# A change to a kernel

A Trainium2 kernel in raw Bass. Each change is traced through the code before it is run; then its result is given, and at the end why.

## The inputs

From the reference program:

~~~python
D_MODEL = 1024
BATCH = 1
SEQ = 1024
DEPTH = 2
DEC_BATCH = 8
DEC_SEQ = 1
PAST_LEN = 256
PAGE_SIZE = 128
HA = 4
DA = 128
WA = HA * DA
HB = 4
DKB = 64
DVB = 64
WB = HB * DVB
DC = 256
CONV_W = 31
D_FF = 2816
FFN_CONV_W = 3
Q_BLOCK = 128
RET_CHUNK = 128
ROPE_BASE = 10000.0
EPS = 1e-6
COL_SIZES = (WA, WA, WA, HA, HB * DKB, HB * DKB, WB, WB, DC, DC)
N_IN = sum(COL_SIZES)
kernel_name = 'hybrid_fox_retnet_conformer_decoder_step'
F32 = jnp.float32
_drawn_inputs = setup_inputs
def setup_inputs(seed: int = 0) -> dict:
    key = jax.random.key(seed)
    ks = jax.random.split(key, 32)
    n_pages = PAST_LEN // PAGE_SIZE
    n_used = DEC_BATCH * n_pages
    n_pool = n_used + (n_used + 3) // 4
    perm = jax.random.permutation(ks[0], n_pool)
    page_table = perm[:n_used].reshape(DEC_BATCH, n_pages).astype(jnp.int32)
    def nrm(k, shape, s):
        return jax.random.normal(k, shape, F32) * s
    return {
        'x_prompt': nrm(ks[1], (BATCH, SEQ, D_MODEL), 1.0),
        'x_sample': nrm(ks[2], (DEC_BATCH, DEC_SEQ, D_MODEL), 1.0),
        'cache_k': nrm(ks[3], (DEPTH, n_pool, PAGE_SIZE, HA, DA), 1.0),
        'cache_v': nrm(ks[4], (DEPTH, n_pool, PAGE_SIZE, HA, DA), 1.0),
        'cache_logf': jax.nn.log_sigmoid(4.0 + nrm(ks[5], (DEPTH, n_pool, PAGE_SIZE, HA), 1.0)),
        'state_ret': nrm(ks[6], (DEPTH, DEC_BATCH, HB, DKB, DVB), 0.5),
        'state_conv': nrm(ks[7], (DEPTH, DEC_BATCH, CONV_W - 1, DC), 1.0),
        'state_ffn_conv': nrm(ks[8], (DEPTH, DEC_BATCH, FFN_CONV_W - 1, 2 * D_FF), 1.0),
        'page_table': page_table,
        'c_prompt': nrm(ks[9], (BATCH, D_MODEL), 1.0),
        'c_sample': nrm(ks[10], (DEC_BATCH, D_MODEL), 1.0),
        'ada_w': nrm(ks[11], (DEPTH, D_MODEL, 6 * D_MODEL), 0.5 * D_MODEL ** -0.5),
        'ada_b': nrm(ks[12], (DEPTH, 6 * D_MODEL), 0.02),
        'norms': 1.0 + nrm(ks[13], (DEPTH, 4, D_MODEL), 0.1),
        'w_in': nrm(ks[14], (DEPTH, D_MODEL, N_IN), D_MODEL ** -0.5),
        'b_f': 4.0 + nrm(ks[15], (DEPTH, HA), 0.5),
        'ret_gn_g': 1.0 + nrm(ks[16], (DEPTH, WB), 0.1),
        'conv_w': nrm(ks[17], (DEPTH, CONV_W, DC), CONV_W ** -0.5),
        'conv_b': nrm(ks[18], (DEPTH, DC), 0.02),
        'conv_ln_g': 1.0 + nrm(ks[19], (DEPTH, DC), 0.1),
        'conv_ln_b': nrm(ks[20], (DEPTH, DC), 0.02),
        'w_o': nrm(ks[21], (DEPTH, D_MODEL, D_MODEL), D_MODEL ** -0.5),
        'ffn_up': nrm(ks[22], (DEPTH, D_MODEL, 2 * D_FF), D_MODEL ** -0.5),
        'ffn_conv_w': nrm(ks[23], (DEPTH, FFN_CONV_W, 2 * D_FF), FFN_CONV_W ** -0.5),
        'ffn_conv_b': nrm(ks[24], (DEPTH, 2 * D_FF), 0.02),
        'ffn_down': nrm(ks[25], (DEPTH, D_FF, D_MODEL), D_FF ** -0.5),
    }
def setup_inputs(seed=0):
    import zlib
    import numpy as np
    out = dict(_drawn_inputs(seed))
    spreads = {}
    factors = {'cache_logf': 3.351, 'conv_b': 4.886, 'conv_ln_b': 8.0, 'ffn_conv_b': 5.34}
    for name, (base, spread) in spreads.items():
        noise = np.random.default_rng([zlib.crc32(name.encode()), seed]).standard_normal(out[name].shape)
        drawn = base * np.exp(spread * noise) if base else spread * noise
        out[name] = __import__('jax').numpy.asarray(drawn.astype(out[name].dtype))
    for name, factor in factors.items():
        out[name] = (out[name] * factor).astype(out[name].dtype)
    return out
~~~

## The kernel

This version passes the check below. Parts that the changes do not touch are left out, as marked.

~~~python
from contextlib import ExitStack
import numpy as np
import concourse.bass as bass
from concourse import mybir
F32 = mybir.dt.float32
F32R = mybir.dt.float32r
BF16 = mybir.dt.bfloat16
I32 = mybir.dt.int32
ALU = mybir.AluOpType
ACT = mybir.ActivationFunctionType
AX_X = mybir.AxisListType.X
P = 128
D_MODEL, TP, S, DEPTH = 1024, 1024, 8, 2
NT = TP + S
KD = D_MODEL // P
HA, DA, HB, DB, DC = 4, 128, 4, 64, 256
# ... lines 17 to 19 left out
FT = D_FF // P
PAST, PAGE = 256, 128
NPG = PAST // PAGE
EPS = 1e-6
NC8 = TP // P
TC = NC8 + 1
# ... lines 26 to 29 left out
A_SCALE = DA ** -0.5
# ... lines 31 to 35 left out
HALVES = ((0, 512), (512, 1024))
# ... lines 37 to 47 left out
        at, n = CONST[name]
# ... lines 49 to 67 left out
    half = DB // 2
# ... lines 69 to 82 left out
        self.e, self.sem, self.n = e, sem, 0
# ... lines 84 to 105 left out
    last = None
# ... lines 107 to 120 left out
def const(k, name):
    at, n = CONST[name]
    return k.consts[:, at:at + n]
def bc(ap, axis, n):
    shape = list(ap.shape)
    shape.insert(axis, n)
    return ap.unsqueeze(axis).to_broadcast(shape)
def block_entry(k):
    nc, d = k.nc, k.dram
    with ExitStack() as ctx:
        sb = lambda n, s, t=F32: ctx.enter_context(nc.sbuf_tensor(k.tag + n, s, t))
        ps = lambda n, s, t=F32: ctx.enter_context(nc.psum_tensor(k.tag + n, s, t))
        sem = lambda n: ctx.enter_context(nc.semaphore(n))
# ... lines 134 to 138 left out
        loaded, const_loaded, turned, moved, csilu, cturned, zeroed = (
# ... lines 140 to 157 left out
            dve.tensor_copy(k.ident_bf[:, :], const(k, "ident"))
# ... lines 159 to 173 left out
        def _(pe):
            ident = const(k, "ident")
# ... lines 176 to 194 left out
V_ADA, V_NORM, V_CB, V_LG, V_LB, V_GN = 0, 48, 80, 82, 84, 86
def block_modulation(k, L):
# ... lines 197 to 201 left out
    with ExitStack() as ctx:
        sb = lambda n, s, t=F32: ctx.enter_context(nc.sbuf_tensor(k.tag + n, s, t))
# ... lines 204 to 207 left out
        sq = [sb(f"msq{i}", [P, NT]) for i in range(3)]
# ... lines 209 to 215 left out
        (product_done, row_ready, turned, added, c_ready, rows_loaded, rows_turned, scaled, summed, sums_ready, link_v) = (
            k.sem(n) for n in ("product_done", "row_ready", "turned", "added", "c_ready", "rows_loaded", "rows_turned", "scaled",
                               "summed", "sums_ready", "link_v"))
# ... lines 219 to 222 left out
        row = lambda a: a.rearrange("(r p) -> r p", p=P)
# ... lines 224 to 238 left out
        def _(pe):
            def turn(b):
# ... lines 241 to 322 left out
        last = pe.matmul(st[0:w, c:c + 1], tile[:, c * P:c * P + w], const(k, "ones")[:, 0:1],
                         start=(first and c == 0), stop=final, skip_group_check=True)
# ... lines 325 to 333 left out
    return dve.tensor_tensor(diag[:, :, :], bc(const(k, "ident"), 1, TC), bc(k.inv[:, :], 2, P), ALU.mult)
# ... lines 335 to 337 left out
        last = pe.matmul(rb[:, OFF + a:OFF + b], const(k, "ones"), flat[:, a:b], start=True, stop=True)
    return last
POOL_LOWS = (0, 2, 4, 6)
class Normed:
# ... lines 342 to 360 left out
    def on_act(self, act):
# ... lines 362 to 364 left out
        for kk in range(KD):
            act.wait_ge(self.h_scaled, kk + 1)
            ht, hi, bias = self.h[kk % 3], k.h_hi[:, kk, 0:TP], k.mod[:, self.shift, kk, 0:1]
# ... lines 368 to 403 left out
def block_project(k, L):
    nc, d = k.nc, k.dram
    tiles = [COL_CA + DC, COL_CA, COL_CA + DC + P, COL_CA + P] + [COL_BQ + P * j for j in range(6)]
    with ExitStack() as ctx:
        sb = lambda n, s, t=F32: ctx.enter_context(nc.sbuf_tensor(k.tag + n, s, t))
# ... lines 409 to 422 left out
        normed = Normed(k, slot[0], [u[:, 0, 0:TP], u[:, 1, 0:TP], swap[:, 0:TP]], hs, 0, 1)
        diag_ready, rb_ready = k.sem("diag_ready"), k.sem("rb_ready")
# ... lines 425 to 500 left out
        def _(pe):
            ident = const(k, "ident")
# ... lines 503 to 560 left out
        def _(act):
# ... lines 562 to 569 left out
            for i in range(nt):
# ... lines 571 to 597 left out
                elif 4 <= i < 8:
# ... lines 599 to 605 left out
                    for quad in range(4):
                        src = 32 * (quad ^ 1)
# ... lines 608 to 615 left out
        def _(dve):
# ... lines 617 to 666 left out
            for part, row, plus in ((2, 1, 0.0), (4, 2, 1.0), (5, 3, 0.0)):
                mod_gain(k, dve, part, row, plus).then_inc(k.quiet, 1)
PASS = ((0, 344), (344, 688), (688, NT))
NORM_COLS = ((0, 384), (384, 768), (768, NT))
N_TILES = 3 * HA + 2
N_PASS = 3 * N_TILES
ROW_AT = (0, 1, 0, 3, 0, 0, 0, 0)
ST = 400
def block_mixer(k, L):
    nc, d = k.nc, k.dram
    with ExitStack() as ctx:
        sb = lambda n, s, t=F32: ctx.enter_context(nc.sbuf_tensor(k.tag + n, s, t))
        ps = lambda n, s: ctx.enter_context(nc.psum_tensor(k.tag + n, s, F32))
        arena = k.x[:, :, :].rearrange("p a b -> p (a b)")
        q, kf = ([arena[:, NT * (2 * n + i):NT * (2 * n + i) + NT] for i in range(2)] for n in range(2))
        vf, bias = arena[:, 4 * NT:5 * NT], arena[:, 5 * NT:5 * NT + TP]
# ... lines 683 to 698 stand in the diff
        gv, gy, gt = (sb(n, [P, TC * (HB + 1)]) for n in ("gv", "gy", "gt"))
        dense = [ps(f"dense{i}", [P, BANK]) for i in range(2)]
# ... lines 701 to 709 stand in the diff
             "state_loaded", "turned", "scored", "kz_done", "kv_moved", "att_done", "qxi_done", "ready", "up_ready",
             "state_done", "moved", "pre_link", "cum_ready", "qk_ready", "vst_ready", "samp_ready", "samp_link", "samp_read",
# ... lines 712 to 718 stand in the diff
        N_POOL = d["cache_k"].shape[1]
        (lf_loaded, e_ready, b_ready, lg_ready, qk_ready2, rows_ready, rows_link, neg_ready, exp_done, prob_ready, pt_ready) = (
            k.sem("p_" + n) for n in ("lf_loaded", "e_ready", "b_ready", "lg_ready", "qk_ready", "rows_ready", "rows_link", "neg_ready",
                                      "exp_done", "prob_ready", "pt_ready"))
        R = S * HA
# ... lines 724 to 730 stand in the diff
        LAST = N_PASS + 4
        def column(n):
            if n >= 3 * HA:
                return COL_BQ + P * (6 + n - 3 * HA)
            return (2 * HA * DA, 0, HA * DA)[n % 3] + DA * (n // 3)
        def phase(p):
            h, at = divmod(p - 9, 9)
            return (h, at) if p >= 9 and h < HA else (HA, p - 9 - 9 * HA) if p >= 9 else (-1, at)
# ... lines 739 to 743 left out
        def _(sp):
            def load(n):
                if n >= 3:
                    sp.wait_ge(lo_done, n - 2)
                src = w_in[:, :, column(n):column(n) + P] if n < N_TILES else w_o[:, :, P * (n - N_TILES):P * (n - N_TILES) + P]
# ... lines 749 to 751 left out
            def load_keys(h):
                if h == 0:
                    sp.wait_ge(tapped, 2 * CONV_W - TAPS_EARLY)
                elif h < 3:
                    sp.wait_ge(prod_done, 2 * h)
                else:
                    sp.wait_ge(scored, NC8 * 3)
                    sp.wait_ge(turned, 9)
                    sp.wait_ge(new_done, 9)
                for n in range(S * NPG):
                    sp.dma_start(pages[h][:, n % NPG, DA * (n // NPG):DA * (n // NPG) + DA],
                                 d["cache_k"][L, bass.ds(page(n), 1), :, h, :].rearrange("o p n -> p (o n)")).then_inc(k_loaded[h % 2], 16)
            def store(h):
                sp.wait_ge(tok_moved, 3 * h + 3)
                for name, src in (("k_prompt", k_tok), ("v_prompt", v_tok[h % 2])):
# ... lines 767 to 773 stand in the diff
                    "s h d e -> (h d) s e")).then_inc(state_loaded, 16)
            load(2)
# ... lines 776 to 812 left out
        def _(pe):
            ident, ones, pair = (const(k, n) for n in ("ident", "ones", "pair"))
# ... lines 815 to 863 left out
            def back(c):
                b = c % 2
                pe.wait_ge(kv_moved, c + 1)
                pe.wait_ge(att_done, c + 1)
                pe.wait_ge(qxi_done, c + 1)
                pe.wait_ge(state_done, c + 1)
                if c == 0:
                    pe.wait_ge(samp_read, 2)
                    pe.wait_ge(cum_read, 1)
                else:
                    pe.wait_ge(r_moved, c)
                for hh in range(2):
                    for hp in range(2):
                        pe.matmul(o_bank[64 * hp:64 * hp + 64, P * hh:P * hh + P], vt[b][:, P * hh + 64 * hp:P * hh + 64 * hp + 64],
# ... lines 878 to 883 left out
                for hh in range(2):
                    for hp in range(2):
                        cols = slice(P * hh + 64 * hp, P * hh + 64 * hp + 64)
                        last = pe.matmul(x_bank[64 * hp:64 * hp + 64, 64 * hh:64 * hh + 64], kz[b][:, cols], vt[b][:, cols],
                                         start=True, stop=True)
                last.then_inc(up_ready, 1)
            def turn_blocks(src):
# ... lines 891 to 905 stand in the diff
                else:
                    pe.wait_ge(p_moved, NC8 * h)
                pe.wait_ge(evac, 9 * h + 3)
                turn_blocks(vf)
            def turn_keys(h):
                pe.wait_ge(tok_moved, 3 * h + 1)
                pe.wait_ge(evac, 9 * h + 9)
                turn_blocks(kf[h % 2])
                if h == 0:
# ... lines 915 to 926 stand in the diff
                pe.matmul(sc[:, a0 + n - P:a0 + n], k.ident_bf[:, :], k.mask_bf[:, :], start=True, stop=False, skip_group_check=True)
                for a, b in HALVES:
                    if a < n:
                        last = pe.matmul(sc[:, a0 + a:a0 + min(b, n)], q[h % 2][:, P * i:P * i + P], kf[h % 2][:, a:min(b, n)],
                                         start=(b < n), stop=True, skip_group_check=True)
                last.then_inc(scored, 1)
            def turn_probs(h, i):
                pe.wait_ge(normed, NC8 * h + i + 1)
                if i < 2:
                    pe.wait_ge(tok_moved, 3 * h + 2)
                else:
                    pe.wait_ge(p_moved, NC8 * h + (i - 1 if i < 4 else i))
                for c in range(i + 1):
                    to = score_cols(i)[0] + P * c
                    last = pe.transpose(turn[:, to:to + P], prob[i % 2][:, P * c:P * c + P], ident)
                last.then_inc(p_turned, 1)
            def values(h, i):
# ... lines 944 to 956 stand in the diff
                    row = P * (ROW_AT[i] + c)
                    last = pe.matmul(o_bank[:, at:at + P], v_tok[h % 2][:, P * c:P * c + P], prob_t[:, row:row + P],
                                     start=(c == 0), stop=(c == i))
                last.then_inc(o_ready, 1)
            def attention(h, at):
                if at == 0:
# ... lines 963 to 969 stand in the diff
                elif at == 1:
                    scores(h, 0)
                    scores(h, 1)
                    turn_keys(h)
                elif at == 2:
# ... lines 975 to 991 left out
                elif at == 6:
                    values(h, 4)
                    turn_probs(h, 5)
                    scores(h, 7)
# ... lines 996 to 1017 stand in the diff
                if n == 0:
                    pe.wait_ge(state_done, 1 + NC8)
# ... lines 1020 to 1044 left out
            def norm_rows(n):
                pe.wait_ge(g_diag, n + 1)
                a, b = NORM_COLS[n % 3]
                if n < 6:
                    for hp in range(2):
                        last = pe.matmul(x_bank[64 * hp:64 * hp + 64, 0:b - a], ones[:, 0:64], gdiag[hp][:, 0:b - a], start=True,
                                         stop=True)
                else:
                    last = pe.matmul(x_bank[:, 0:b - a], ones, gdiag[n % 2][:, 0:b - a], start=True, stop=True)
# ... lines 1054 to 1060 stand in the diff
                    pe.matmul(out, const(k, "after"), lf[:, :, pg, :], start=True, stop=False)
                    for later in range(pg + 1, NPG):
                        pe.matmul(out, ones, lf[:, :, later, :], start=False, stop=False)
                    last = pe.matmul(out, ones, e_new, start=False, stop=True)
# ... lines 1065 to 1072 left out
            def sample_probs():
# ... lines 1074 to 1076 left out
                pe.matmul(x_bank[:, 2 * R:3 * R], ones[0:R, :], dnew, start=True, stop=True).then_inc(pt_ready, 1)
            for p in range(LAST):
                if p < N_PASS:
                    dense_pass(p)
                h, at = phase(p)
                if p == 0:
                    samples()
                if 2 <= p <= 9:
# ... lines 1085 to 1090 stand in the diff
                    norm_sums(p - 12)
                if 11 <= p < 20:
# ... lines 1093 to 1100 stand in the diff
                    sample_rows()
                if p == 42:
                    sample_probs()
        @block.scalar
        def _(act):
            def high(n):
# ... lines 1107 to 1109 left out
                act.activation(k.w_hi[n % 2][:, :, :], k.w_raw[n % 2][:, :, :], ACT.Copy).then_inc(hi_done, 1)
            def move_pass(p):
# ... lines 1112 to 1118 left out
                if h >= 1 and t == 0:
                    if p % 3 == 0:
                        act.wait_ge(new_done, 3 * h)
                    act.wait_ge(turned, 3 * h - 2 if p % 3 < 2 else 3 * h)
                if h >= 2 and t == 1 and p % 3 == 0:
                    act.wait_ge(scored, NC8 * (h - 1))
                dst = (vf, q[h % 2], kf[h % 2])[t]
                act.activation(dst[:, a:b], out, ACT.Copy).then_inc(evac, 1)
            def ret_values(c):
                act.wait_ge(kz_done, c + 1)
# ... lines 1129 to 1135 stand in the diff
                               ACT.Copy).then_inc(r_moved, 1)
            def exp(h, i):
                act.wait_ge(neg, NC8 * h + i + 1)
                n = width(i)
                act.activation(prob[i % 2][:, 0:n], prob[i % 2][:, 0:n], ACT.Exp, scale=A_SCALE, bias=nb[:, i % 2:i % 2 + 1],
                               accum_out=rs[:, i % 2:i % 2 + 1]).then_inc(expd, 1)
            def move_probs(h, i):
                act.wait_ge(p_turned, NC8 * h + i + 1)
                act.wait_ge(o_ready, NC8 * h + (0 if i < 2 else 2 if i < 4 else i))
                a, n, row = score_cols(i)[0], width(i), P * ROW_AT[i]
                act.activation(prob_t[:, row:row + n], turn[:, a:a + n], ACT.Copy).then_inc(p_moved, 1)
            def attention(h, at):
# ... lines 1148 to 1155 stand in the diff
                elif at == 1:
                    act.wait_ge(turned, 3 * h + 2)
                    act.wait_ge(stored, 64 * h)
                    act.activation(k_tok, turn[:, :], ACT.Copy).then_inc(tok_moved, 1)
# ... lines 1160 to 1167 stand in the diff
                    for i in ((2, 3) if at == 2 else (4,)):
                        exp(h, i)
                else:
                    if at >= 5:
# ... lines 1172 to 1177 stand in the diff
                    act.wait_ge(g_centred, n + 1)
                    if n >= 2:
                        act.wait_ge(g_sq_used, n - 1)
                    act.activation(sq[n % 2][:, 0:b - a], qr[:, n // 3, a:b], ACT.Square).then_inc(g_sq, 1)
                else:
                    act.wait_ge(g_sq_used, n)
                    act.wait_ge(g_centred, n + 1)
                    for i in range(2):
                        act.activation(sq[i][:, 0:b - a], k.cat[:, 6 + i, a:b], ACT.Square).then_inc(g_sq, 1)
            high(1)
            for p in range(LAST):
# ... lines 1189 to 1196 left out
                    ret_values(p - 1)
                if 2 <= p <= 9:
# ... lines 1199 to 1204 stand in the diff
                    act.wait_ge(neg_ready, 1)
                    act.activation(rows, rows, ACT.Exp, bias=one[:, 1:2], accum_out=one[:, 2:3]).then_inc(exp_done, 1)
                if p == 33:
                    for j in range(2):
                        act.wait_ge(g_scaled, 11 + j)
                        act.activation(k.cat[:, 6 + j, :], k.cat[:, 6 + j, :], ACT.Silu, scale=k.vecs[:, 0, V_LG + j:V_LG + j + 1],
                                       bias=k.vecs[:, 0, V_LB + j:V_LB + j + 1]).then_inc(k.quiet, 1)
        @block.vector
        def _(dve):
# ... lines 1214 to 1217 left out
            def samples_in():
                dve.tensor_tensor(sq3(0), qs, ks, ALU.mult).then_inc(qk_ready, 1)
                for hh in range(2):
                    op = dve.tensor_tensor(vst[:, S * hh:S * hh + S, :], bc(const(k, "stack"), 1, S), bc(vs[:, hh, :], 2, DB), ALU.mult)
                    op.then_inc(k.quiet, 1) if hh == 0 else op.then_inc(vst_ready, 1)
# ... lines 1223 to 1229 stand in the diff
                    dve.tensor_tensor(vst[:, S * hh:S * hh + S, :], sc[:, 512 * hh:512 * hh + 512].rearrange(
                        "p (s e) -> p s e", s=S), bc(ks[:, hh, :], 2, DB), ALU.mult).then_inc(samp_link, 1)
                for hh in range(2):
                    dve.scalar_tensor_tensor(qr[:, hh, TP:NT], o_bank[:, S * hh:S * hh + S], const(k, "gone")[:, hh:hh + 1],
                                             small[:, 1, S * hh:S * hh + S], ALU.mult, ALU.add).then_inc(samp_read, 1)
                dve.wait_ge(samp_link, 3)
                for hh in range(2):
                    dve.scalar_tensor_tensor(s0[:, hh, :, :], s0[:, hh, :, :], const(k, "gone")[:, hh:hh + 1],
                                             vst[:, S * hh:S * hh + S, :], ALU.mult, ALU.add).then_inc(samp_link, 1)
            def prepare(c):
                b = c % 2
# ... lines 1241 to 1247 stand in the diff
                                  ALU.mult).then_inc(qxi_done, 1)
                dve.wait_ge(r_scored, c + 1)
                dve.tensor_tensor(att[b][:, :, :], sc[:, :].rearrange("p (a b) -> p a b", a=2)[:, :, 0:256],
                                  decay.rearrange("p (a b) -> p a b", a=2), ALU.mult).then_inc(att_done, 1)
            def update(c):
                dve.wait_ge(up_ready, c + 1)
                for hh in range(2):
                    op = dve.scalar_tensor_tensor(state[:, hh, :], state[:, hh, :], const(k, "gchunk")[:, hh:hh + 1],
# ... lines 1256 to 1275 stand in the diff
                if i >= 2:
                    dve.wait_ge(p_turned, g - 1)
                elif h >= 1:
                    dve.wait_ge(p_turned, NC8 * h)
                dve.tensor_tensor_reduce(out=prob[i % 2][:, 0:n], in0=sc[:, a:b], in1=bias[:, 0:n], scale=1.0,
                                         scalar=-3e38, op0=ALU.add, op1=ALU.max, accum_out=mx[:, i % 2:i % 2 + 1]).then_inc(top, 1)
                dve.wait_ge(top, g + 1)
                dve.tensor_scalar(nb[:, i % 2:i % 2 + 1], mx[:, i % 2:i % 2 + 1], -A_SCALE, None, ALU.mult).then_inc(neg, 1)
            def normalize(h, i):
                g, n = NC8 * h + i, width(i)
                dve.wait_ge(expd, g + 1)
                dve.reciprocal(rr[:, i % 2:i % 2 + 1], rs[:, i % 2:i % 2 + 1]).then_inc(summed, 1)
                dve.wait_ge(summed, g + 1)
                dve.tensor_scalar(prob[i % 2][:, 0:n], prob[i % 2][:, 0:n], rr[:, i % 2:i % 2 + 1], None, ALU.mult).then_inc(normed, 1)
# ... lines 1290 to 1313 left out
            def row_diag(n):
# ... lines 1315 to 1318 left out
                for hp in range(2 if n < 6 else 1):
                    if n < 6:
                        row = gy[:, 0:TC * HB].rearrange("p (c h) -> p c h", h=HB)[:, c0:c0 + blocks, 2 * (n // 3) + hp]
                    else:
                        row = gy[:, TC * HB + c0:TC * HB + c0 + blocks]
                    op = dve.tensor_tensor(gdiag[hp if n < 6 else n % 2][:, 0:P * blocks].rearrange("p (c n) -> p c n", n=P),
                                           bc(const(k, "ident"), 1, blocks), bc(row, 2, P), ALU.mult)
                    op.then_inc(k.quiet, 1) if n < 6 and hp == 0 else op.then_inc(g_diag, 1)
            def apply_rows(n):
                dve.wait_ge(g_rows, n + 1)
                a, b = NORM_COLS[n % 3]
                if n < 6:
                    dve.tensor_tensor(kr[:, n // 3, a:b], qr[:, n // 3, a:b], x_bank[:, 0:b - a], ALU.mult).then_inc(g_scaled, 1)
                else:
                    for i in range(2):
# ... lines 1334 to 1349 stand in the diff
            link = Link(dve, rows_link)
            def sample_terms():
                dve.tensor_tensor(e_new, bc(const(k, "ident")[:, P - S:P], 2, HA), bc(k.logf[:, 8 * HA:9 * HA], 1, S), ALU.mult).then_inc(e_ready, 1)
                dve.wait_ge(new_done, 3 * HA)
                dve.tensor_tensor(qk, k.q_new[:, :, :].rearrange("p h s -> p s h"), k.k_new[:, :, :].rearrange("p h s -> p s h"),
                                  ALU.mult).then_inc(qk_ready2, 1)
            def sample_logits():
                dve.wait_ge(b_ready, 1)
                dve.wait_ge(lg_done, 2 * HA)
                flat = k.lg[:, :, :, :].rearrange("p g s h -> p (g s h)")
                dve.scalar_tensor_tensor(flat, flat, A_SCALE, x_bank[:, 0:NPG * R], ALU.mult, ALU.add).then_inc(lg_ready, 1)
# ... lines 1361 to 1366 left out
            def sample_normalize():
# ... lines 1368 to 1371 left out
                dve.tensor_scalar(dnew, const(k, "ident")[0:R, 0:R], rows[:, PAST:PAST + 1], None, ALU.mult).then_inc(prob_ready, 1)
            def sample_turned():
                dve.wait_ge(pt_ready, 1)
                dve.tensor_copy(k.lg[:, :, :, :].rearrange("p g s h -> p (g s h)"), x_bank[:, 0:NPG * R]).then_inc(k.quiet, 1)
                v_new = k.v_new[:, :, :].rearrange("p h s -> p s h")
                dve.tensor_tensor(v_new, v_new, x_bank[:, 2 * R:3 * R].rearrange("p (s h) -> p s h", h=HA), ALU.mult).then_inc(k.quiet, 1)
# ... lines 1378 to 1382 left out
            clink = Link(dve, tapped)
            for p in range(LAST):
                h, at = phase(p)
                if p == 0:
# ... lines 1387 to 1392 stand in the diff
                    update(p - 2)
                if p >= 9:
# ... lines 1395 to 1405 left out
                    inverse()
                if 23 <= p < 32:
# ... lines 1408 to 1419 stand in the diff
                if p == 39:
                    sample_logits()
                if p == 40:
                    sample_top()
                if p == 41:
                    sample_normalize()
                if p == 42:
# ... lines 1427 to 1434 stand in the diff
HALF_PARTS = (((0, 512),), ((0, 260), (260, 520)))
OUT_SLOT = 2 * BANK
# ... lines 1437 to 1486 left out
    last = None
# ... lines 1488 to 1495 left out
class HalfJoin:
# ... lines 1497 to 1513 left out
            last = pe.matmul(self.st[0:w, c:c + 1], tile[:, c * P:c * P + w], const(self.k, "ones")[:, 0:1], start=True, stop=True,
                             skip_group_check=True)
# ... lines 1516 to 1530 left out
            link(dve.tensor_tensor(self.diag[:, 4 * P:4 * P + S].unsqueeze(1), const(k, "ident")[:, 0:S].unsqueeze(1),
                                   bc(self.y[:, 4:5], 2, S), ALU.mult))
        dve.tensor_tensor(self.diag[:, 0:4 * P].rearrange("p (a b) -> p a b", b=P), bc(const(k, "ident"), 1, 4),
                          bc(self.y[:, 0:4], 2, P), ALU.mult).then_inc(self.diag_ready, 1)
# ... lines 1535 to 1603 left out
    def act_norm(self, act):
# ... lines 1605 to 1608 left out
        for kk in range(KD):
            act.wait_ge(self.h_scaled, kk + 1)
            ht, hi, bias = self.ring[kk % 3][:, 0:512], k.h_hi[:, kk, self.cols], k.mod[:, shift, kk, 0:1]
# ... lines 1612 to 1620 left out
def block_tail(k, L):
    nc, d = k.nc, k.dram
    with ExitStack() as ctx:
        sb = lambda n, s, t=F32: ctx.enter_context(nc.sbuf_tensor(k.tag + n, s, t))
# ... lines 1625 to 1644 left out
        v_loaded, pt_moved, v_summed, orow_ready, turned, cat_done, samp_hi, samp_lo, x_back = (k.sem(n) for n in (
# ... lines 1646 to 1710 left out
        def _(pe):
            ident = const(k, "ident")
# ... lines 1713 to 1724 left out
            def sample_values(n):
# ... lines 1726 to 1728 left out
                s, pg = divmod(n, NPG)
# ... lines 1730 to 1866 left out
        def _(act):
# ... lines 1868 to 1920 left out
            def read_out(hf, i, half):
# ... lines 1922 to 1941 left out
                act.activation(t_ab[half][:, 0:w], raw[half][:, 2:2 + w], ACT.Identity, scale=vec[:, 3, c:c + 1],
                               bias=vec[:, 3, c + 2 * FT:c + 2 * FT + 1]).then_inc(tapped, 1)
# ... lines 1944 to 2134 left out
def block_exit(k):
    nc, d = k.nc, k.dram
    with ExitStack() as ctx:
        sb = lambda n, s, t=F32: ctx.enter_context(nc.sbuf_tensor(k.tag + n, s, t))
        ps = lambda n, s, t=F32: ctx.enter_context(nc.psum_tensor(k.tag + n, s, t))
        sem = lambda n: ctx.enter_context(nc.semaphore(n))
        yrow = sb("yrow", [P, TC, D_MODEL])
        bank = [ps(f"ybank{i}", [P, 512]) for i in range(2)]
        turned, moved, stored = sem("y_turned"), [sem("y_moved_dve"), sem("y_moved_act")], sem("y_stored")
# ... lines 2144 to 2146 left out
        def _(pe):
            for n, (c, half) in enumerate(steps):
# ... lines 2149 to 2151 left out
                for j in range(4):
                    src = k.x[:, 4 * half + j, P * c:P * c + w]
# ... lines 2154 to 2164 left out
        def _(act):
            for n in range(1, len(steps), 2):
# ... lines 2167 to 2169 left out
                act.activation(yrow[0:w, c, 512:1024], bank[1][0:w, :], ACT.Copy).then_inc(moved[1], 1)
        @block.sync
        def _(sp):
            for c in range(TC):
                sp.wait_ge(moved[0], c + 1)
                sp.wait_ge(moved[1], c + 1)
                if c < NC8:
                    sp.dma_start(d["y_prompt"][0, P * c:P * c + P, :], yrow[:, c, :]).then_inc(stored, 16)
                else:
                    sp.dma_start(d["y_sample"][:, 0, :], yrow[0:S, c, :]).then_inc(stored, 16)
            sp.wait_ge(stored, 16 * TC)
def trunk(nc, dram):
    k = K()
    k.nc, k.dram, k.tag = nc, dram, ""
    with ExitStack() as ctx:
# ... lines 2185 to 2190 stand in the diff
        k.pages = sb("pages", [1, S * NPG], I32)
        k.cT = sb("cT", [P, KD, 9])
# ... lines 2193 to 2196 left out
        k.ncum = sb("ncum", [P, NC8 * HA])
        k.q_new, k.k_new, k.v_new = (sb(n, [P, HA, S]) for n in ("q_new", "k_new", "v_new"))
# ... lines 2199 to 2210 left out
        k.sem = signal
# ... lines 2212 to 2218 left out
        for L in range(DEPTH):
# ... lines 2220 to 2225 left out
            with ExitStack() as wide:
                k.h_hi, k.h_lo = (wide.enter_context(nc.sbuf_tensor(k.tag + n, [P, KD, NT], F32R)) for n in ("h_hi", "h_lo"))
# ... lines 2228 to 2230 left out
            with ExitStack() as wide:
                k.h_hi, k.h_lo = (wide.enter_context(nc.sbuf_tensor(k.tag + n, [P, KD, NT], F32R)) for n in ("g_hi", "g_lo"))
# ... lines 2233 to 2265 left out
~~~

## The check

Each version is built for the chip and then run in the instruction-level simulator with its race detector on. The run must end, and the outputs must be finite and agree with the reference within bounds. A version can fail by a data race, a semaphore race, a deadlock, NaN or inf, wrong values, a read of memory that it has not written, or a refusal by the build. The simulator fills memory that was never written with NaN and refuses most reads of bytes that still belong to an earlier tile.

## Change 1, to the kernel above

~~~diff
--- before.py
+++ after.py
@@ -683,16 +683,18 @@
         k_tok, prob_t = (arena[:, 5 * NT + TP * n:5 * NT + TP * n + TP] for n in (1, 2))
         v_tok = [sb(f"v_tok{i}", [P, TP]) for i in range(2)]
         prob = [sb(f"prob{i}", [P, TP]) for i in range(2)]
-        kv_new = sb("kv_new", [S, 2, P])
+        new_rows = sb("new_rows", [S, 3, P])
         mx, nb, rs, rr = (sb(n, [P, 2]) for n in ("mx", "nb", "rs", "rr"))
         state = sb("state", [P, 2, DB])
-        kz, vt = ([sb(f"{n}{i}", [P, 2 * P]) for i in range(2)] for n in ("kz", "vt"))
+        kzvt = sb("kzvt", [P, S * DA])
+        kz, vt = ([kzvt[:, 2 * P * (2 * n + i):2 * P * (2 * n + i) + 2 * P] for i in range(2)] for n in range(2))
+        q_all = kzvt
         both_att = sb("att", [P, 2, 2, 2 * P])
         att = [both_att[:, i, :, :] for i in range(2)]
         prod = both_att[:, :, :, :].rearrange("p a b c -> p a (b c)")
         qxi = [sb(f"qxi{i}", [P, 2, P]) for i in range(2)]
         small = sb("small", [P, 2, 2 * S])
-        pre = sb("pre", [P, NC8 * HA])
+        pre = kzvt[:, 0:NC8 * HA]
         s0 = prob[0][:, :].rearrange("p (a s e) -> p a s e", a=2, s=S)
         vst = prob[1][:, :].rearrange("p (a e) -> p a e", e=DB)
         sq, gdiag = ([sb(f"{n}{i}", [P, 3 * P]) for i in range(2)] for n in ("gsq", "gdiag"))
@@ -701,9 +703,9 @@
         sc, turn, o_bank, x_bank = ps("sc", [P, 2 * BANK]), ps("turn", [P, 2 * BANK]), ps("o_bank", [P, BANK]), ps("x_bank", [P, BANK])
         loaded = [k.sem("m_loaded0"), k.sem("m_loaded1")]
         hi_done, lo_done, pass_done, evac = (k.sem("m_" + n) for n in ("hi_done", "lo_done", "pass_done", "evac"))
-        (turned, tok_moved, new_done, diag_ready, bias_ready, bias_moved, scored, top, neg, expd, summed, normed, p_turned,
+        (turned, tok_moved, new_done, bias_turned, bias_moved, bias_held, bias_loaded, scored, top, neg, expd, summed, normed, p_turned,
          p_moved, o_ready, o_moved, stored) = (k.sem("a_" + n) for n in (
-             "turned", "tok_moved", "new_done", "diag_ready", "bias_ready", "bias_moved", "scored", "top", "neg", "expd",
+             "turned", "tok_moved", "new_done", "bias_turned", "bias_moved", "bias_held", "bias_loaded", "scored", "top", "neg", "expd",
              "summed", "normed", "p_turned", "p_moved", "o_ready", "o_moved", "stored"))
         (state_loaded, r_turned, r_scored, kz_done, kv_moved, att_done, qxi_done, r_ready, up_ready, state_done, r_moved,
          pre_link, cum_ready, qk_ready, vst_ready, samp_ready, samp_link, samp_read, cum_read, ret_stored) = (k.sem("r_" + n) for n in (
@@ -712,7 +714,7 @@
              "cum_read", "stored"))
         g_ready, g_centred, g_sq, g_sums, g_sq_used, g_link, g_diag, g_rows, g_scaled, gate_done = (k.sem("g_" + n) for n in (
             "ready", "centred", "sq", "sums", "sq_used", "link", "diag", "rows", "scaled", "gate_done"))
-        tapped, q_spread, prod_done, lg_done = (k.sem(n) for n in ("tapped", "q_spread", "prod_done", "lg_done"))
+        tapped, q_held, q_loaded, prod_done, lg_done = (k.sem(n) for n in ("tapped", "q_held", "q_loaded", "prod_done", "lg_done"))
         pages = [k.cat[:, 4:6, 0:S * DA]] * 3 + [arena[:, 0:4 * NT].rearrange("p (a b) -> p a b", b=NT)[:, 0:4:2, 0:S * DA]]
         k_loaded = [k.sem(f"k_loaded{i}") for i in range(2)]
         w_o = d["w_o"][L].rearrange("(k p) n -> p k n", p=P)
@@ -724,7 +726,9 @@
         lf = sq[0][:, 0:NPG * R].rearrange("p (s g h) -> p s g h", s=S, g=NPG)
         e_new, qk = (sq[1][:, R * i:R * i + R].rearrange("p (s h) -> p s h", h=HA) for i in range(2))
         rows, dnew, one = gdiag[0][0:R, 0:PAST + 1], gdiag[1][0:R, 0:R], gdiag[1][0:R, R:R + 4]
-        SPREADS = {14: (0, 0), 20: (0, 1), 23: (1, 0), 29: (1, 1), 32: (2, 0), 33: (2, 1), 37: (3, 0), 38: (3, 1)}
+        bias_rows = sq[0][0:HA * NC8, 0:P]
+        Q_LOADS = {12: 0, 21: 1, 30: 2, 34: 3}
+        PRODUCTS = {14: (0, 0), 20: (0, 1), 23: (1, 0), 29: (1, 1), 32: (2, 0), 33: (2, 1), 37: (3, 0), 38: (3, 1)}
         qr, kr, vr = k.q_ret, k.k_ret, k.v_ret
         block = ctx.enter_context(nc.Block())
         w_in = d["w_in"][L].rearrange("(k p) n -> p k n", p=P)
@@ -767,7 +771,7 @@
                     sp.dma_start(d[name][L, 0, :, h, :].rearrange("(c p) n -> p c n", p=P),
                                  src[:, :].rearrange("p (c n) -> p c n", n=P)).then_inc(stored, 16)
                 for n, name in enumerate(("k_sample", "v_sample")):
-                    sp.dma_start(d[name][L, :, 0, h, :], kv_new[:, n, :]).then_inc(stored, 16)
+                    sp.dma_start(d[name][L, :, 0, h, :], new_rows[:, n, :]).then_inc(stored, 16)
             load(1)
             for hh in range(2):
                 sp.dma_start(s0[:, hh, :, :], d["state_ret"][L, :, 2 * hh:2 * hh + 2].rearrange(
@@ -891,15 +895,9 @@
                 for c in range(NC8):
                     last = pe.transpose(turn[:, P * c:P * c + P], src[:, P * c:P * c + P], ident)
                 last.then_inc(turned, 1)
-            def spread_bias(h):
-                pe.wait_ge(diag_ready, h + 1)
-                if h == 0:
-                    pe.wait_ge(att_done, NC8)
-                else:
-                    pe.wait_ge(top, NC8 * h)
-                for a, b in HALVES:
-                    last = pe.matmul(sc[:, a:b], ones, bias[:, a:b], start=True, stop=True)
-                last.then_inc(bias_ready, 1)
+            def turn_bias():
+                pe.wait_ge(cum_read, 1)
+                pe.matmul(x_bank[0:HA * NC8, P:2 * P], k.ncum[:, :], ident, start=True, stop=True).then_inc(bias_turned, 1)
             def turn_values(h):
                 if h == 0:
                     pe.wait_ge(kv_moved, NC8)
@@ -915,12 +913,14 @@
                     pe.wait_ge(r_moved, NC8)
                 else:
                     pe.wait_ge(o_moved, NC8 * h)
-                for n, src in enumerate((kf[h % 2], vf)):
+                for n, src in enumerate((kf[h % 2], vf, q[h % 2])):
                     last = pe.matmul(o_bank[0:S, P * n:P * n + P], src[:, TP:NT], ident, start=True, stop=True)
                 last.then_inc(turned, 1)
             def scores(h, i):
-                if i == 0:
-                    pe.wait_ge(bias_moved, h + 1)
+                if i == 0 and h == 0:
+                    pe.wait_ge(att_done, NC8)
+                elif i == 0:
+                    pe.wait_ge(top, NC8 * h)
                 elif i >= 2:
                     pe.wait_ge(top, NC8 * h + (i - 1 if i < 4 else i))
                 a0, n = score_cols(i)[0], width(i)
@@ -944,13 +944,9 @@
                 pe.wait_ge(p_moved, NC8 * h + i + 1)
                 if i < 4:
                     pe.wait_ge(tok_moved, 3 * h + 3)
-                    if i == 0 and h in (1, 2):
-                        pe.wait_ge(prod_done, 2 * h)
                     if i == 2:
                         pe.wait_ge(o_moved, NC8 * h + 2)
                 else:
-                    if i == 4 and h < 2:
-                        pe.wait_ge(prod_done, 2 * h + 1)
                     pe.wait_ge(o_moved, NC8 * h + i)
                 at = P * (i % 4)
                 for c in range(i + 1):
@@ -963,7 +959,6 @@
                     if h >= 1:
                         values(h - 1, 7)
                     if h < HA:
-                        spread_bias(h)
                         turn_values(h)
                 elif h == HA:
                     return
@@ -996,22 +991,6 @@
                 else:
                     values(h, at - 2)
                     turn_probs(h, at - 1)
-            def spread_query(p):
-                h, half = SPREADS[p]
-                ph, at = phase(p)
-                pe.wait_ge(new_done, 3 * h + 2)
-                if h >= 2:
-                    pe.wait_ge(g_scaled, 12)
-                    pe.wait_ge(prod_done, 2 * h + half)
-                elif at == 2:
-                    pe.wait_ge(tok_moved, 3 * ph + 3)
-                else:
-                    pe.wait_ge(o_moved, NC8 * ph + 4)
-                for j in range(4):
-                    s = 4 * half + j
-                    last = pe.matmul((x_bank if h >= 2 else o_bank)[:, P * j:P * j + P], k.q_new[:, h, s:s + 1].to_broadcast([P, P]), ident,
-                                     start=True, stop=True)
-                last.then_inc(q_spread, 1)
             def norm_mean(n):
                 if n == 6:
                     pe.wait_ge(tapped, 2 * CONV_W - TAPS_EARLY)
@@ -1054,7 +1033,7 @@
                 last.then_inc(g_rows, 1)
             def sample_bias():
                 pe.wait_ge(e_ready, 1)
-                pe.wait_ge(prod_done, 2 * HA)
+                pe.wait_ge(g_scaled, 12)
                 pe.wait_ge(lf_loaded, 16 * S * NPG)
                 for pg in range(NPG):
                     out = x_bank[:, R * pg:R * pg + R]
@@ -1085,6 +1064,8 @@
                     back(p - 2)
                 if 1 <= p <= 8:
                     front(p - 1)
+                if p == 1:
+                    turn_bias()
                 if p >= 9:
                     attention(h, at)
                 if 12 <= p < 21:
@@ -1093,8 +1074,6 @@
                     norm_mean(p - 11)
                 if 23 <= p < 32:
                     norm_rows(p - 23)
-                if p in SPREADS:
-                    spread_query(p)
                 if p == 39:
                     sample_bias()
                 if p == 40:
@@ -1129,7 +1108,7 @@
                 if c >= 2:
                     act.wait_ge(up_ready, c - 1)
                 at = BANK * (c % 2) + 256
-                act.activation(vt[c % 2][:, :], turn[:, at:at + 256], ACT.Copy).then_inc(kv_moved, 1)
+                act.activation(vt[c % 2], turn[:, at:at + 256], ACT.Copy).then_inc(kv_moved, 1)
             def ret_out(c):
                 act.wait_ge(r_ready, c + 1)
                 act.activation(qr[:, :, P * c:P * c + P], o_bank[:, 0:256].rearrange("p (a b) -> p a b", a=2),
@@ -1148,8 +1127,6 @@
                 if h == HA:
                     return
                 if at == 0:
-                    act.wait_ge(bias_ready, h + 1)
-                    act.activation(bias, sc[:, :], ACT.Copy).then_inc(bias_moved, 1)
                     act.wait_ge(turned, 3 * h + 1)
                     act.wait_ge(o_ready, NC8 * h)
                     act.activation(v_tok[h % 2][:, :], turn[:, :], ACT.Copy).then_inc(tok_moved, 1)
@@ -1160,8 +1137,12 @@
                     exp(h, 0)
                     exp(h, 1)
                     act.wait_ge(turned, 3 * h + 3)
-                    act.activation(kv_new[:, :, :], o_bank[0:S, 0:2 * P].rearrange("p (a n) -> p a n", a=2),
+                    if h >= 1:
+                        act.wait_ge(q_held, 16 * h)
+                    act.activation(new_rows[:, :, :], o_bank[0:S, 0:3 * P].rearrange("p (a n) -> p a n", a=3),
                                    ACT.Copy).then_inc(tok_moved, 1)
+                    act.wait_ge(tok_moved, 3 * h + 3)
+                    act.dma_start(k.q_hold[L, h], new_rows[:, 2, :]).then_inc(q_held, 16)
                 elif at <= 3:
                     move_probs(h, 2 * at - 4)
                     move_probs(h, 2 * at - 3)
@@ -1172,6 +1153,24 @@
                         move_probs(h, at - 1)
                     if at <= 6:
                         exp(h, at + 1)
+                    if at == 7 and h < HA - 1:
+                        load_bias(h + 1)
+            def hold_bias():
+                act.wait_ge(bias_moved, 1)
+                act.dma_start(k.bias_hold[L].rearrange("h (c n) -> (h c) n", n=P), bias_rows).then_inc(bias_held, 16)
+            def load_bias(h):
+                if h == 0:
+                    act.wait_ge(bias_held, 16)
+                else:
+                    act.wait_ge(top, NC8 * h)
+                act.dma_start(bias, k.bias_hold[L, h:h + 1].to_broadcast([P, TP])).then_inc(bias_loaded, 16)
+            def load_query(h):
+                act.wait_ge(q_held, 16 * (h + 1))
+                if h == 0:
+                    act.wait_ge(up_ready, NC8)
+                else:
+                    act.wait_ge(prod_done, 2 * h)
+                act.dma_start(q_all[:, :], k.q_hold[L, h:h + 1].rearrange("o s n -> o (s n)").to_broadcast([P, S * DA])).then_inc(q_loaded, 16)
             def squares(n):
                 a, b = NORM_COLS[n % 3]
                 if n < 6:
@@ -1199,6 +1198,12 @@
                     ret_out(p - 2)
                 if p >= 9 and not (p < N_PASS and at == 0 and h < HA and h >= 1):
                     attention(h, at)
+                if p == 2:
+                    hold_bias()
+                if p == 4:
+                    load_bias(0)
+                if p in Q_LOADS:
+                    load_query(Q_LOADS[p])
                 if 11 <= p < 20:
                     squares(p - 11)
                 if p == 41:
@@ -1223,7 +1228,9 @@
                 dve.memset(state[:, :, :], 0.0).then_inc(state_done, 1)
             def samples_out():
                 dve.wait_ge(cum_ready, 1)
-                dve.tensor_scalar(k.ncum[:, :], x_bank[:, 0:NC8 * HA], -1.0 / A_SCALE, None, ALU.mult).then_inc(cum_read, 1)
+                dve.tensor_scalar(k.ncum[:, :].rearrange("p (h c) -> p h c", h=HA),
+                                  x_bank[:, 0:NC8 * HA].rearrange("p (c h) -> p h c", h=HA), -1.0 / A_SCALE, None,
+                                  ALU.mult).then_inc(cum_read, 1)
                 dve.wait_ge(samp_ready, 1)
                 slink(dve.tensor_tensor(sq3(1), turn[:, BANK:BANK + 2 * S].rearrange("p (a s) -> p a s", a=2), vs, ALU.mult))
                 for hh in range(2):
@@ -1241,7 +1248,7 @@
                 dve.wait_ge(r_turned, c + 1)
                 if c >= 2:
                     dve.wait_ge(up_ready, c - 1)
-                dve.tensor_tensor(kz[b][:, :].rearrange("p (h e) -> p h e", h=HB),
+                dve.tensor_tensor(kz[b].rearrange("p (h e) -> p h e", h=HB),
                                   turn[:, BANK * b:BANK * b + 256].rearrange("p (h e) -> p h e", h=HB), bc(zeta, 2, DB),
                                   ALU.mult).then_inc(kz_done, 1)
                 dve.tensor_tensor(qxi[b][:, :, :], qr[:, :, P * c:P * c + P], xi.rearrange("p (a b) -> p a b", a=2),
@@ -1256,20 +1263,17 @@
                                                   x_bank[:, 64 * hh:64 * hh + 64], ALU.mult, ALU.add)
                     op.then_inc(k.quiet, 1) if hh == 0 else op.then_inc(state_done, 1)
                 dve.wait_ge(state_done, c + 2)
+            def move_bias():
+                dve.wait_ge(bias_turned, 1)
+                dve.tensor_copy(bias_rows, x_bank[0:HA * NC8, P:2 * P]).then_inc(bias_moved, 1)
             def new_token(h, t):
                 dve.wait_ge(evac, 9 * h + 3 * t + 3)
                 src, dst = ((vf, k.v_new), (q[h % 2], k.q_new), (kf[h % 2], k.k_new))[t]
                 dve.tensor_copy(dst[:, h, :], src[:, TP:NT]).then_inc(new_done, 1)
-            def bias_diag(h):
-                if h == 0:
-                    dve.wait_ge(cum_read, 1)
-                row = k.ncum[:, h:NC8 * HA:HA]
-                dve.tensor_tensor(bias.rearrange("p (c n) -> p c n", n=P), bc(const(k, "ident"), 1, NC8), bc(row, 2, P),
-                                  ALU.mult).then_inc(diag_ready, 1)
             def top_of(h, i):
                 g, n, (a, b) = NC8 * h + i, width(i), score_cols(i)
                 if i == 0:
-                    dve.wait_ge(bias_moved, h + 1)
+                    dve.wait_ge(bias_loaded, 16 * (h + 1))
                     if h == 0:
                         dve.wait_ge(ret_stored, 32)
                 dve.wait_ge(scored, g + 1)
@@ -1334,16 +1338,16 @@
                         op = dve.tensor_tensor(k.cat[:, 6 + i, a:b], k.cat[:, 6 + i, a:b], x_bank[:, 0:b - a], ALU.mult)
                         op.then_inc(g_scaled, 1)
             def multiply(p):
-                h, half = SPREADS[p]
+                h, half = PRODUCTS[p]
                 if half == 0:
                     dve.wait_ge(k_loaded[h % 2], 16 * S * NPG * (h // 2 + 1))
                 if 2 * h + half >= 1:
                     dve.wait_ge(lg_done, 2 * h + half)
-                dve.wait_ge(q_spread, 2 * h + half + 1)
-                dve.tensor_tensor(prod, pages[h][:, :, 512 * half:512 * half + 512], bc((x_bank if h >= 2 else o_bank)[:, :], 1, NPG),
+                dve.wait_ge(q_loaded, 16 * (h + 1))
+                dve.tensor_tensor(prod, pages[h][:, :, 512 * half:512 * half + 512], bc(q_all[:, 512 * half:512 * half + 512], 1, NPG),
                                   ALU.mult).then_inc(prod_done, 1)
             def reduce(p):
-                h, half = SPREADS[p]
+                h, half = PRODUCTS[p]
                 dve.wait_ge(prod_done, 2 * h + half + 1)
                 dve.tensor_reduce(k.lg[:, :, 4 * half:4 * half + 4, h], prod.rearrange("p g (s n) -> p g s n", n=DA), AX_X,
                                   ALU.add).then_inc(lg_done, 1)
@@ -1387,6 +1391,8 @@
                     samples_out()
                 if 1 <= p <= 8:
                     prepare(p - 1)
+                if p == 1:
+                    move_bias()
                 if 1 <= p <= 2 * CONV_W - TAPS_EARLY:
                     clink(conv_tap(k, dve, TAPS_EARLY + p - 1))
                 if 2 <= p <= 9:
@@ -1408,12 +1414,12 @@
                     apply_rows(p - 23)
                 if 22 <= p < 31:
                     row_diag(p - 22)
-                if p in SPREADS:
+                if p in PRODUCTS:
                     multiply(p)
                 if p >= 9:
                     for i in tops:
                         normalize(h, i)
-                if p in SPREADS:
+                if p in PRODUCTS:
                     reduce(p)
                 if p == 38:
                     sample_terms()
@@ -1427,8 +1433,6 @@
                     sample_turned()
                 if p % 3 == 2 and p < 9 * HA:
                     new_token(p // 9, p % 9 // 3)
-                if p % 9 == 8 and p // 9 < HA:
-                    bias_diag(p // 9)
                 if p in (39, 42):
                     gate((p - 39) // 3)
 HALF_AT, HALF_W, HALF_BASE, HALF_TILES = (0, 512), (512, 520), (0, 252), (4, 5)
@@ -2185,6 +2189,8 @@
         sb = lambda n, s, t=F32: ctx.enter_context(nc.sbuf_tensor(k.tag + n, s, t))
         k.x = sb("x_res", [P, KD, NT])
         k.x_hold = nc.dram_tensor("x_hold", (P, KD * NT), F32).ap()
+        k.bias_hold = nc.dram_tensor("bias_hold", (DEPTH, HA, TP), F32).ap()
+        k.q_hold = nc.dram_tensor("q_hold", (DEPTH, HA, S, DA), F32).ap()
         k.cat = sb("cat", [P, KD, NT])
         k.consts = sb("consts", [P, N_CONST])
         k.ident_bf, k.mask_bf = sb("ident_bf", [P, P], BF16), sb("mask_bf", [P, P], BF16)
~~~

### Trace

1. The diff, hunk by hunk.
 - Buffers: `kv_new` becomes `new_rows` [S, 3, P]. `kz`, `vt`, `pre` and `q_all` become views of `kzvt` [P, 1024].
 - Semaphores: `diag_ready`, `bias_ready` and `q_spread` go. `bias_turned`, `bias_held`, `bias_loaded`, `q_held` and `q_loaded` come; `bias_moved` gets a new meaning.
 - Tables: `bias_rows` is a view of `sq[0]`. `SPREADS` is renamed `PRODUCTS`. `Q_LOADS = {12: 0, 21: 1, 30: 2, 34: 3}` is new.
 - SP: sample stores read `new_rows`.
 - PE: `spread_bias` and `spread_query` go. `turn_bias` writes `x_bank[0:32, 128:256]`. `turn_keys` writes a third block, `o_bank[0:8, 256:384]`. `scores`, `values` and `sample_bias` change waits.
 - ACT: the bias copy goes. A store into `q_hold`, and `hold_bias`, `load_bias` and `load_query`, are added.
 - DVE: `ncum` is laid out (h c). `bias_diag` goes and `move_bias` is added. `multiply` reads `q_all`.
 - trunk: DRAM `bias_hold` and `q_hold` are added.

2. Does sharing `kzvt` overwrite anything live? `kz` takes columns 0:256 and 256:512; `vt` takes 512:768 and 768:1024. `pre` takes 0:32, inside `kz[0]`. The DVE waits `cum_ready` in `samples_out()` at p = 0, before `prepare(0)` writes `kz[0]` at p = 1. The cumulative matmul has therefore read `pre` by then. `load_query(0)` waits `up_ready, NC8`, which comes from the last PE reads of `kz` and `vt`. Later loads wait `prod_done, 2 * h`, so both halves of the previous head have been multiplied. The overlap is ordered.

3. Bias values. `turn_bias` gives out[m, n] = ncum[n, m] with m = 8h + c. `hold_bias` stores 32 rows as "(h c) n", so row h of `bias_hold` has ncum for (h, c) at column 128c + n. The old diagonal and ones product put the same value in that column. The broadcast to 128 partitions agrees. Other readers of `k.ncum`, if any, are in lines left out.

4. `bias` reuse. `load_bias(0)` at p = 4 waits `bias_held, 16`. For head h + 1 it runs at at = 7 and waits `top, NC8 * (h + 1)`: 8, 16, 24. `exp(h, 7)` ran on ACT at at = 6 and itself needed `neg` for that row, so this wait can be met. `top_of(h, 0)` waits 16, 32, 48, 64 on `bias_loaded`, with one DMA in flight at a time. The full multiple of 16 means landed data. `bias_rows` is free before `squares` at p = 11, because ACT already waited for `bias_held` at p = 4.

5. Removed waits. `scores(h, 0)` used to be held by `bias_moved`, with `spread_bias` carrying `att_done` or `top`. It now waits `att_done, 8` for h = 0 and `top, 8h` later, so `sc` is free of its old readers. The `prod_done` waits in `values` protected spread data in `o_bank`, which nothing puts there now. `sample_bias` waits `g_scaled, 12`, the count that `apply_rows` ends on: six for n < 6, two for each of three later trips.

6. `x_bank` around p = 1. `turn_bias` waits `cum_read`, so it follows the DVE read of the bank. `move_bias` then reads `x_bank[0:32, 128:256]` on the DVE, after `prepare(0)`. At p = 2 PE runs `back(0)`, which writes `x_bank` columns 0:128. Is that after `move_bias`? `back(0)` waits `kv_moved` 1, `att_done` 1, `qxi_done` 1, `state_done` 1, `samp_read` 2 and `cum_read` 1. The DVE increments among these all come from `samples_in`, `samples_out` or `prepare(0)`, ahead of `move_bias`. No printed wait names `bias_moved` on PE. The columns differ, but the Trainium skill's PSUM page says two engines in one bank and quadrant collide even at disjoint columns. `dense_pass(2)` stands between on PE and probably gives the copy time to finish, but its lines are left out and time is not order. This stays open as a possible bank conflict.

7. Query rows. `turn_keys` waits `evac, 9 * h + 9`, which covers `q[h % 2]`. The `o_bank` block ends at 384 of 512 columns. ACT copies it with `new_rows`, after `stored, 64 * h` and `q_held, 16 * h`, so the old stores have finished reading. Then it waits `tok_moved, 3 * h + 3` and issues the DMA into `k.q_hold[L, h]`. `values(h, 0)` waits for the same `tok_moved`. Memory order is sound here.

8. When is `q_held` raised? Its only increment is in ACT's `attention(h, 1)`. `phase` uses `divmod(p - 9, 9)`, so at = 1 falls at p = 10, 19, 28 and 37 for heads 0 to 3.
 - p = 12: `load_query(0)` waits 16, raised at p = 10.
 - p = 21: `load_query(1)` waits 32, raised at p = 19. It also needs `prod_done` 2, from products at 14 and 20.
 - p = 30: `load_query(2)` waits 48, raised at p = 28. It needs `prod_done` 4, from products at 23 and 29.
 - p = 34: `load_query(3)` runs `act.wait_ge(q_held, 64)`. Only three stores have been issued, so the value stops at 48. The fourth store is at p = 37, later in ACT's own stream.

9. Could another path bring the fourth store earlier? At p = 34, `phase` gives (2, 7), so the ACT loop calls `attention(2, 7)`, not head 3. The special case that moves attention concerns only at = 0. The old code served head 3 at p = 37 from `k.q_new`, whose head-3 query is written by `new_token(3, 1)` at p = 32. The new path needs `turn_keys(3)` at p = 37 instead. `q_held` is a new name, so unprinted unchanged lines cannot increment it. Could the semaphore be carried over or reset in ACT's favour? `q_held` comes from `k.sem` like its neighbours, and the waits 16, 32 and 48 are written as counts from zero; nothing printed adds to it.

10. Consequence. ACT blocks at p = 34 for ever. It makes no later `evac` or `expd` increments, so PE and DVE stop behind it. `multiply` at p = 37 would also wait `q_loaded, 64`, which cannot come. This holds on every schedule, already in layer 0.

11. Weighing. The missing order in step 6 comes earlier in the program but depends on timing, or on how the detector treats disjoint columns of one bank. The wait in step 8 is a self-wait on one in-order engine and cannot be met. The forecast is a deadlock: ACT waits at `load_query(3)` for a store that it would itself issue three passes later.

Verdict before the run: it deadlocks (chance of passing: 2 in 100).

### Result

The version failed with a data race.

~~~text
PsumBankConflict: PSUM bank conflict (core 0): PE WRITE(L0/x_bank) and the earlier DVE READ(L0/x_bank) both use PSUM bank 7, partitions 0-31, and nothing orders them: the earlier instruction is DVE instruction #163 and engine PE is only synchronized with DVE instructions through #162.
Prior Instruction I-5985 : DVE TensorCopy wait:S[signal11]>=1 out=[dt.float32@L0/gsq0_set:[[384, 32], [1, 128]]] in=[dt.float32@L0/x_bank_set+128:[[512, 32], [1, 128]]]  update:S[signal12]++1
Current Instruction I-3607 :  PE Matmult out=[dt.float32@L0/x_bank_set:[[512, 64], [1, 64]]] in=[dt.float32@L0/kzvt_set+512:[[1024, 128], [1, 64]], dt.float32@L0/kzvt_set:[[1024, 128], [1, 64]]] start_tensor_calc=True stop_tensor_calc=True tile_size=(128, 64) tile_position=(0, 0) 
~~~

## Trying a fix

Step 6 found this: DVE #163 is `move_bias` reading `L0/x_bank` at +128, and PE's matmul is `back(0)` writing it, synchronized only through #162. `back(0)` needs `bias_moved`. Step 8's unreachable `q_held` count of 64 stands behind it, so head 3's load moves to pass 37.

~~~diff
--- before.py
+++ after.py
@@ -728,5 +728,5 @@
         rows, dnew, one = gdiag[0][0:R, 0:PAST + 1], gdiag[1][0:R, 0:R], gdiag[1][0:R, R:R + 4]
         bias_rows = sq[0][0:HA * NC8, 0:P]
-        Q_LOADS = {12: 0, 21: 1, 30: 2, 34: 3}
+        Q_LOADS = {12: 0, 21: 1, 30: 2, 37: 3}
         PRODUCTS = {14: (0, 0), 20: (0, 1), 23: (1, 0), 29: (1, 1), 32: (2, 0), 33: (2, 1), 37: (3, 0), 38: (3, 1)}
         qr, kr, vr = k.q_ret, k.k_ret, k.v_ret
@@ -875,4 +875,5 @@
                     pe.wait_ge(samp_read, 2)
                     pe.wait_ge(cum_read, 1)
+                    pe.wait_ge(bias_moved, 1)
                 else:
                     pe.wait_ge(r_moved, c)
~~~

`bias_moved` 1 is raised in pass 1 and needs only `turn_bias`, already issued by PE, so `back(0)` can pass. In pass 37 ACT stores head 3's query inside `attention(3, 1)` before loading it; `prod_done` 6 comes at pass 33. The new risk is that DVE's `multiply` waits on ACT in the same pass; `top_of` likely precedes it in left-out lines. Another hidden fault, such as an unseen reader of `k.ncum`, weighs more. Chance of passing: 82 in 100.

The patched version passed the check.

The run confirms the order in the simulator; the patched version was not run on a chip. Both hunks cure real faults, though no run tested the `Q_LOADS` hunk alone. The forecast's "needs only `turn_bias`" is false: `move_bias` also follows `prepare(0)`, which waits for `front(0)`. Its place for `top_of` is a guess. The kept `cum_read` wait is redundant. `move_bias` before `prepare(0)` would also order the read, provided that `front(0)`, whose lines are left out, waits for nothing from `prepare(0)`; this was not run.

## Why change 1 failed

The deciding rule comes from the message, and the Trainium skill's PSUM page agrees: two engines may not use one bank and quadrant at once, even at disjoint columns. On a chip an overlap raises `PSUM_COLLISION` and can corrupt the read; whether the two would overlap there is not run. Before the change, `cum_read` and `samp_read` covered the DVE reads that `samples_out` makes of PSUM.

The second rule is that an engine cannot wait for an increment that stands later in its own stream.

The trace in hindsight. Step 6 found the pair and the missing wait. Step 11 then set it below the deadlock because it "depends on timing, or on how the detector treats disjoint columns". That was the error. The detector asks whether a wait orders the two, whatever the timing, and the page that step 6 cited had already answered the question of columns. The matmul is issued at p = 2 and the stuck wait at p = 34, so the conflict is met first.

Steps 8 to 10 recount correctly. No run met that second fault, since the check of the failing version stopped earlier and the one try mended both. The printed lines alone prove it: both the wait and the store that it needs are in ACT's stream, in the wrong order. The patched version has them in the right order.

To carry over. When a change adds an engine's access to a PSUM bank that another engine uses next, look for a wait on that access, or on a later compute instruction of the same engine, before the next use, by bank and quadrant and not by column. A wait on the instruction just before the access does not cover it, and a conflict that no wait orders should be ranked by where it is met, not by likely timing.
